# A change to a kernel

A Trainium2 kernel in Tile. Each change is traced through the code before it is run; then its result is given, and at the end why.

## The inputs

From the reference program:

~~~python
D_MODEL = 1024
BATCH = 1
SEQ = 512
DEPTH = 1
N_META = 16
CHUNK = 64
N_PAD = CHUNK - N_META
GLA_HEADS = 4
GLA_DK = 128
GLA_DV = 256
GLA_KEY = GLA_HEADS * GLA_DK
GLA_VAL = GLA_HEADS * GLA_DV
GATE_RANK = 16
GATE_TAU = 16.0
SSM_WIDTH = D_MODEL
SSM_GROUP = 16
SSM_GROUPS = SSM_WIDTH // SSM_GROUP
SSM_STATE = 64
D_FF = 4 * D_MODEL
EPS = 1e-6
Q_END = GLA_KEY
K_END = Q_END + GLA_KEY
V_END = K_END + GLA_VAL
R_END = V_END + GLA_VAL
A_END = R_END + GATE_RANK
U_END = A_END + SSM_WIDTH
G1_END = U_END + D_MODEL
IN_WIDTH = G1_END + D_MODEL
kernel_name = "hybrid_gla_s5_gated_block"
~~~

The reference program's inputs, by name, type and shape:

~~~text
x: float32 [1, 512, 1024]
meta_tokens: float32 [16, 1024]
g_mix_pre: float32 [1, 1024]
w_in: float32 [1, 1024, 6160]
w_gate_up: float32 [1, 16, 512]
b_gate: float32 [1, 512]
gla_norm_g: float32 [1, 4, 256]
w_o_gla: float32 [1, 1024, 1024]
a_re: float32 [1, 64, 64]
a_im: float32 [1, 64, 64]
log_step: float32 [1, 64]
b_re: float32 [1, 64, 64, 16]
b_im: float32 [1, 64, 64, 16]
c_re: float32 [1, 64, 16, 64]
c_im: float32 [1, 64, 16, 64]
d_skip: float32 [1, 1024]
w_glu: float32 [1, 1024, 2048]
b_glu: float32 [1, 2048]
w_out: float32 [1, 1024, 1024]
g_mix_post: float32 [1, 1024]
g_ffn_pre: float32 [1, 1024]
w_ff1: float32 [1, 1024, 4096]
w_ff2: float32 [1, 4096, 1024]
g_ffn_post: float32 [1, 1024]
~~~

## The kernel

This version passes the check below. Parts that the changes do not touch are left out, as marked.

~~~python
from contextlib import ExitStack
from itertools import zip_longest
import concourse.bass as bass
import concourse.tile as tile
from concourse import mybir
from concourse._compat import with_exitstack
from concourse.masks import make_identity
F32 = mybir.dt.float32
F32R = mybir.dt.float32r
I32 = mybir.dt.int32
AF = mybir.ActivationFunctionType
ALU = mybir.AluOpType
PSUM = bass.MemoryType.PSUM
DRAM = bass.MemoryType.DRAM
P = 128
D = 1024
KT = D // P
SEQ = 512
NM = 16
NT = NM + SEQ
HALVES = ((0, 256), (256, NT))
TT = SEQ // P
HEADS = 4
# ... lines 24 to 29 left out
LEAD = 32
TAIL = 56
TAU = 16.0
CH = 64
T8 = 8
NCK = NT // T8
NST = NCK - 1
# ... lines 37 to 41 left out
C_Q, C_K, C_V, C_R, C_A, C_U, C_ZG, C_ZS = 0, 512, 1024, 2048, 3072, 3088, 4112, 5136
@with_exitstack
def hybrid_block(ctx: ExitStack, tc: tile.TileContext, io, out: bass.AP):
    nc = tc.nc
    V, S, G = nc.vector, nc.scalar, nc.gpsimd
    pinned = [False]
    class PE:
        @staticmethod
        def matmul(*args, **kw):
            ins = nc.tensor.matmul(*args, **kw)
            return tc.keep_in_program_order(ins) if pinned[0] else ins
# ... lines 53 to 63 left out
    def mk(pool, shape, dt=F32, tag=None, **kw):
        count[0] += 1
        name = f"{tag or 'x'}_{count[0]}"
        size = 1
        for n in shape[1:]:
            size *= n
        if pool not in lined or size % LINE == 0:
            return pool.tile(shape, dt, tag=tag or name, name=name, **kw)
        t = pool.tile([shape[0], -(-size // LINE) * LINE], dt, tag=tag or name, name=name, **kw)[:, :size]
        if len(shape) == 2:
            return t
        dims = " ".join("abcd"[: len(shape) - 1])
        return t.rearrange(f"p ({dims}) -> p {dims}", **dict(zip("abcd", shape[1:])))
    def f32(t):
        return t.bitcast(F32)
    def pool(name, bufs=1, space=None, stack=None, side="left", padded=False):
        kw = {"side": side} if space is None else {"space": space}
        if space != DRAM:
            kw["reuse_waits"] = "tile"
        made = (stack or ctx).enter_context(tc.tile_pool(name=name, bufs=bufs, **kw))
        if padded:
            lined.append(made)
        return made
    cst = pool("cst", padded=True)
    wp = pool("wp", padded=True)
    dr = pool("dr", space=DRAM)
    ps_mm = pool("ps_mm", bufs=4, space=PSUM)
    ps_sm = pool("ps_sm", bufs=4, space=PSUM)
    cst.tile([P, LEAD], F32, tag="lead", name="lead")
    pool("top", side="right").tile([P, TAIL], F32, tag="tail", name="tail")
    warm = mk(cst, [P, 1], tag="warm")
    V.memset(warm, 1.0)
    epst = mk(cst, [P, 1], tag="epst")
    V.memset(epst, EPS)
    ident = mk(cst, [P, P], tag="ident")
    make_identity(nc, ident)
# ... lines 100 to 107 stand in the diff
        n = ssum.shape[0]
        parts = mk(pl, [n, 4], tag=tag + "_r", bufs=2)
        a, hm, b, hb = (parts[:, i : i + 1] for i in range(4))
        bias, half = epst[:n], -0.5 * EPS
        if more is not None:
            V.tensor_scalar(b, more, 1.0 / D, EPS, op0=ALU.mult, op1=ALU.add)
            V.tensor_scalar(hb, more, -0.5 / D, -0.5 * EPS, op0=ALU.mult, op1=ALU.add)
            bias, half = b, hb
        S.activation(a, ssum, AF.Sqrt, scale=1.0 / D, bias=bias)
        V.tensor_scalar(hm, ssum, -0.5 / D, half, op0=ALU.mult, op1=ALU.add)
        V.reciprocal(y, a)
        V.scalar_tensor_tensor(a, y, hm, y, op0=ALU.mult, op1=ALU.mult)
        return V.scalar_tensor_tensor(y, a, 1.5, y, op0=ALU.add, op1=ALU.mult)
    def rsqrt(y, ms, pl, tag):
        shape = [ms.shape[0], *ms.shape[1:]]
        V.tensor_scalar(y.bitcast(I32), ms.bitcast(I32), -0.5, -550020641.0, op0=ALU.mult, op1=ALU.add)
        a = mk(pl, shape, tag=f"{tag}_a")
        for i in range(3):
            V.tensor_mul(a, y, y)
            V.scalar_tensor_tensor(a, a, 0.5, ms, op0=ALU.mult, op1=ALU.mult)
            V.scalar_tensor_tensor(y, a, -1.5, y, op0=ALU.add, op1=ALU.mult)
    def split_hi(dst, src, scale=1.0):
        S.activation(dst, src, AF.Copy, scale=scale)
    def raw_w(src):
        kt, n = src.shape[0] // P, src.shape[1]
        raw = mk(wp, [P, kt, P], tag="wraw", bufs=3)
        return nc.sync.dma_start(raw[:, :, :n], src.rearrange("(k p) n -> p k n", p=P)), raw
    def split_w_hi(raw):
        hi = mk(wp, [P, raw.shape[1], P], F32R, tag="whi", bufs=3)
        split_hi(hi, raw)
        return hi
    def split_w_lo(raw, hi):
        lo = mk(wp, [P, raw.shape[1], P], F32R, tag="wlo", bufs=3)
        V.tensor_sub(lo, raw, f32(hi))
        return lo
    def split_w(raw):
        hi = split_w_hi(raw)
        return hi, split_w_lo(raw, hi)
    def load_w(src):
        return [split_w(raw_w(src[:, c : c + P])[1]) for c in range(0, src.shape[1], P)]
    def mm3(ps, whi, wlo, xhi, xlo, kt, within=None):
        for k in range(kt):
            if within and k == within[0]:
                within[1]()
            PE.matmul(ps, whi(k), xhi(k), start=(k == 0), stop=False)
            PE.matmul(ps, whi(k), xlo(k), start=False, stop=False)
            last = PE.matmul(ps, wlo(k), xhi(k), start=False, stop=(k == kt - 1))
        return last
    def feat_tile(w, xh, xl, c0, c1, ps, m=P, kt=KT, within=None):
        hi, lo = w
        return mm3(ps, lambda k: hi[:, k, :m], lambda k: lo[:, k, :m], lambda k: xh[:, k, c0:c1], lambda k: xl[:, k, c0:c1], kt, within)
    def turned_tokens(src, n, q, tag):
        pv = bank(tag).rearrange("p (k t) -> p k t", k=4)
        for k in range(4):
            PE.transpose(pv[:, k, :n], src[:, (4 * q + k) * P : (4 * q + k + 1) * P], ident[:n, :n])
        return pv[:, :, :n]
    def transpose_tokens(src, n, hi, lo, col, tag="mm"):
        for q in range(2):
            pv = turned_tokens(src, n, q, tag)
            dst = slice(4 * q, 4 * q + 4)
            split_hi(hi[:, dst, col : col + n], pv)
            V.tensor_sub(lo[:, dst, col : col + n], pv, f32(hi)[:, dst, col : col + n])
    def cmul(pl, orr, oi, ar, ai, br, bi, shape, tag, eng=V, bufs=1):
        ta = mk(pl, shape, tag=tag + "a", bufs=bufs)
        tb = mk(pl, shape, tag=tag + "b", bufs=bufs)
# ... lines 173 to 175 left out
        ta = mk(pl, shape, tag=tag + "a", bufs=bufs)
        tb = mk(pl, shape, tag=tag + "b", bufs=bufs)
# ... lines 178 to 180 left out
    def erot(E, n, m, pl):
# ... lines 182 to 184 left out
        ta = mk(pl, bc, tag="mta")
        tb = mk(pl, bc, tag="epb")
# ... lines 187 to 190 left out
    skept = ExitStack()
    pq = pool("pq", stack=skept, side="right")
    s5 = ExitStack()
    p5 = pool("p5", stack=s5, side="right")
    st5 = ExitStack()
    qc = pool("qc", stack=st5, side="right")
    s1 = ExitStack()
    px = pool("px", stack=s1, padded=True)
    pinned[0] = True
    xh, xl = (mk(px, [P, KT, LINE + SEQ], F32R, tag=t)[:, :, :NT] for t in ("xh", "xl"))
    w_in = io["w_in"][0]
    sg = ExitStack()
    pg = pool("pg", stack=sg)
    ud = mk(dr, [NBLK, GB, HG, T8, NCK], tag="ud")
    scale_rows = []
    def u_took(ps, ut, q, raw=False):
        a = HALVES[q][0]
        src = ps.rearrange("p (c s) -> p s c", s=T8)
        first, n = NM // T8, 32
        parts = [(first + a // T8, 0, n)]
        if q:
            parts.append((0, n, first))
        for to, c, n in parts:
            dst, got = ut[:, :, to : to + n], src[:, :, c : c + n]
            if raw:
                V.tensor_mul(dst, got, scale_rows[0][:, :, to : to + n])
            else:
                S.copy(dst, got)
    def u_half(w, ut, q):
        a, b = HALVES[q]
        ps = bank("mm")
# ... lines 222 to 226 left out
        return mk(pg, shape, tag="ut", bufs=3)
# ... lines 228 to 237 left out
    N = 64
    ab = mk(qc, [P, 3, N], tag="ab")
    tri = mk(pg, [P, TT, P], I32, tag="tri")
    def scratch():
        return mk(pg, [P, TT, P], tag="sc0", bufs=1)
    trif = scratch()
    G.memset(trif, 1.0)
    G.affine_select(out=trif, in_=trif, pattern=[[0, TT], [1, P]], compare_op=ALU.is_ge, fill=0.0, base=0, channel_multiplier=-1)
# ... lines 246 to 249 left out
    class Noted:
        def __init__(self):
            self.ops = []
        def __getattr__(self, name):
            return lambda *args, **kw: self.ops.append(lambda: getattr(V, name)(*args, **kw))
    def sc2(o, i, a, b, op0, op1):
        N_.tensor_scalar(o, i, a, b, op0=op0, op1=op1)
    def fma(o, i, a, c):
        N_.scalar_tensor_tensor(o, i, a, c, op0=ALU.mult, op1=ALU.add)
    def vexp(x, n, tag):
# ... lines 260 to 263 left out
        sc2(k, x, 1.4426950408889634, MAGIC, ALU.mult, ALU.add)
        sc2(k, k, MAGIC, None, ALU.subtract, ALU.bypass)
# ... lines 266 to 268 left out
        for c in (1.3981999507e-3, 8.3334519073e-3, 4.1665795894e-2, 1.6666665459e-1, 5.0000001201e-1):
            N_.scalar_tensor_tensor(e, e, c, r, op0=ALU.add, op1=ALU.mult)
        N_.scalar_tensor_tensor(e, e, 1.0, r, op0=ALU.add, op1=ALU.mult)
        sc2(e, e, 1.0, None, ALU.add, ALU.bypass)
        sc2(k.bitcast(I32), k, 127.0, 8388608.0, ALU.add, ALU.mult)
# ... lines 274 to 282 left out
    th, mag, j, r, r2, sn, cs, t1, t2, t3, ct, sn2, zr, den = (mk(qc, [P, N], tag=t) for t in ("th", "mag", "j", "r", "r2", "sn", "cs", "t1", "t2", "t3", "ct", "sn2", "zr", "den"))
    def denominator():
        N_.tensor_mul(den, are, are)
        N_.tensor_mul(t3, aim, aim)
        N_.tensor_add(den, den, t3)
        N_.reciprocal(den, den)
    def angle():
        sc2(j, th, 0.6366197723675814, MAGIC, ALU.mult, ALU.add)
        sc2(j, j, MAGIC, None, ALU.subtract, ALU.bypass)
# ... lines 292 to 295 left out
    def sine():
        sc2(sn, r2, -1.9515295891e-4, 8.3321608736e-3, ALU.mult, ALU.add)
        N_.tensor_mul(sn, sn, r2)
        N_.scalar_tensor_tensor(sn, sn, -1.6666654611e-1, r2, op0=ALU.add, op1=ALU.mult)
        N_.scalar_tensor_tensor(sn, sn, 1.0, r, op0=ALU.add, op1=ALU.mult)
    def cosine():
        sc2(cs, r2, 2.443315711809948e-5, -1.388731625493765e-3, ALU.mult, ALU.add)
        N_.tensor_mul(cs, cs, r2)
        N_.scalar_tensor_tensor(cs, cs, 4.166664568298827e-2, r2, op0=ALU.add, op1=ALU.mult)
        N_.scalar_tensor_tensor(cs, cs, -0.5, r2, op0=ALU.add, op1=ALU.mult)
        sc2(cs, cs, 1.0, None, ALU.add, ALU.bypass)
    def quadrant():
        sc2(t1, j, 0.25, MAGIC, ALU.mult, ALU.add)
        sc2(t1, t1, MAGIC, None, ALU.subtract, ALU.bypass)
        fma(j, t1, -4.0, j)
        N_.scalar_tensor_tensor(t1, j, -1.0, j, op0=ALU.mult, op1=ALU.max)
        sc2(t2, t1, -1.0, 2.0, ALU.mult, ALU.add)
        N_.tensor_mul(j, j, t2)
        sc2(t1, t1, -1.0, 1.0, ALU.mult, ALU.add)
    def turned_():
        N_.tensor_mul(ct, cs, t1)
        N_.tensor_mul(t2, sn, j)
        N_.tensor_mul(sn2, sn, t1)
        N_.tensor_mul(t3, cs, j)
        N_.tensor_sub(ct, ct, t2)
        N_.tensor_add(sn2, sn2, t3)
    def ratio():
# ... lines 323 to 325 left out
        sc2(zr, lr, -1.0, None, ALU.add, ALU.bypass)
        N_.tensor_mul(t2, li, aim)
        N_.tensor_mul(t1, zr, are)
        N_.tensor_mul(r, li, are)
        N_.tensor_mul(t3, zr, aim)
        N_.tensor_add(t1, t1, t2)
        N_.tensor_sub(r, r, t3)
        N_.tensor_mul(nat[:, FR, :], t1, den)
        N_.tensor_mul(nat[:, FI, :], r, den)
    def eighth():
        for i in range(3):
            N_.tensor_mul(t1, ct, ct)
            N_.tensor_mul(t2, sn2, sn2)
            N_.scalar_tensor_tensor(sn2, ct, 2.0, sn2, op0=ALU.mult, op1=ALU.mult)
            N_.tensor_sub(ct, t1, t2)
            N_.tensor_mul(mag, mag, mag)
        N_.tensor_mul(t1, ct, ct)
        N_.tensor_mul(t2, sn2, sn2)
        N_.tensor_add(t1, t1, t2)
        sc2(t1, t1, -0.5, 1.5, ALU.mult, ALU.add)
        N_.tensor_mul(nat[:, E8R, :], ct, t1)
        N_.tensor_mul(nat[:, E8I, :], sn2, t1)
# ... lines 348 to 361 left out
    sx = ExitStack()
    pxt = pool("pxt", stack=sx, padded=True)
# ... lines 364 to 366 left out
    nc.scalar.dma_start(g8, io["g_cols"])
    xT = mk(pxt, [P, KT, NT], tag="xT")
    rh, rl = (mk(pxt, [P, KT, LINE + SEQ], F32R, tag=t)[:, :, :NT] for t in ("rh", "rl"))
    raws, xts, loaded = [mk(wp, [P, KT, P], tag="wraw", bufs=3) for _ in range(2)], {}, None
    def behind():
        return tc.issue_after(loaded.ins) if loaded else ExitStack()
    def first_w(queue, i, k, n):
        return queue.dma_start(raws[i][:, k : k + n], w_in[k * P : (k + n) * P, C_U + i * P : C_U + (i + 1) * P].rearrange("(k p) n -> p k n", p=P))
# ... lines 375 to 378 left out
    for i, k, n in (("x", 0, 1), ("x", 1, 1), (0, 2, 2), ("x", 2, 2), (1, 2, 2), ("x", 4, 2), (0, 4, 4), (1, 4, 4), ("x", 6, 2)):
        with behind():
            if i == "x":
                loaded = nc.sync.dma_start(xT[:, k : k + n, :256], io["x_cols0"][:, k : k + n])
            else:
                loaded = first_w(nc.sync, i, k, n)
    idle = bank()
    def busy(n, cols=256):
        for _ in range(n):
            PE.matmul(idle[:, :cols], ones[:, :P], ones[:, :cols], start=True, stop=True)
    def x_load(t):
        n = NM if t == TT else P
        xt = mk(pxt, [P, D], tag="xt", bufs=5)
        xts[t] = xt, n
        return nc.sync.dma_start(xt[:n], io["meta_tokens"] if t == TT else io["x"][0, t * P : (t + 1) * P, :])
    early = []
    for kind, i in (("h", 0), ("h", 4), ("a", 0), ("u", 2), ("x", 0), ("x", 1), ("x", 2), ("x", 3), ("x", 4), ("u", 3), ("u", 4), ("w", 0), ("g", 0), ("u", 5), ("c", 0), ("u", 6), ("u", 7)):
        with behind():
            if kind == "x":
                loaded = x_load(i)
            elif kind == "h":
                loaded = nc.sync.dma_start(xT[:, i : i + 4, 256:], io["x_cols1"][:, i : i + 4])
            elif kind == "a":
                loaded = nc.sync.dma_start(ab, io["a_step"])
            elif kind == "w":
                wraw = mk(pg, [P, KT, 16], tag="waraw")
                loaded = nc.sync.dma_start(wraw, w_in[:, C_A : C_A + 16].rearrange("(k p) n -> p k n", p=P))
            elif kind == "g":
                wgu = scratch()[:96].rearrange("p a b -> p (a b)")
                loaded = nc.sync.dma_start(wgu, io["w_gates"])
# ... lines 409 to 411 left out
            else:
                loaded, raw = raw_w(w_in[:, C_U + i * P : C_U + (i + 1) * P])
# ... lines 414 to 417 left out
    rs = mk(pxt, [P, TT + 1], tag="xrs")
    rows = mk(pxt, [P, NT], tag="xrows")
    scale_rows.append(mk(pxt, [P, T8, NCK], tag="xrowp"))
    V, S = InOrder(nc.vector), InOrder(nc.scalar)
# ... lines 422 to 428 left out
    def squared(i):
        xt, n = xts[i]
# ... lines 431 to 435 left out
        S.activation(a, ms, AF.Sqrt, scale=1.0 / D, bias=epst)
# ... lines 437 to 440 left out
        V.scalar_tensor_tensor(y, a, 1.5, y, op0=ALU.add, op1=ALU.mult)
# ... lines 442 to 448 left out
    def rows_of(q, ps):
        a, b = HALVES[q]
        S.copy(rows[:, a:b], ps[:, : b - a])
        src = ps.rearrange("p (c s) -> p s c", s=T8)
# ... lines 453 to 463 left out
    def low(q, ks):
        cols = slice(*HALVES[q])
        for k in ks:
            kk = slice(k, k + 2)
            V.tensor_sub(xl[:, kk, cols], xT[:, kk, cols], f32(xh)[:, kk, cols])
    def raw_product(w, q, ps, within=None):
# ... lines 470 to 482 left out
    w0, w1 = (tuple(mk(wp, [P, KT, P], F32R, tag=t, bufs=3) for t in ("whi", "wlo")) for _ in range(2))
    for k in range(KT):
        taken_raw(k, 0)
        for w, raw in zip((w0, w1), raws):
# ... lines 487 to 590 left out
        S.activation(ga, ga, AF.Exp, scale=-1.0)
        S.activation(ga, ga, AF.Ln, bias=1.0)
# ... lines 593 to 601 left out
    AHEAD = 2
# ... lines 603 to 605 left out
    def early_slot(before, after):
        n = at[0]
        at[0] += 1
        raw = raws[7] if n == 0 else raw_w(dense[n + AHEAD][0])[1]
        hi = split_w_hi(raw)
        for go in (before, after):
# ... lines 612 to 615 left out
            if hi is not None:
                ready[n + AHEAD] = hi, split_w_lo(raw, hi)
                hi = None
# ... lines 619 to 639 left out
    def gate_slot(c0, m, dst, tile_of=None):
# ... lines 641 to 651 left out
        return mk(pg, [P, NT], tag="ut", bufs=3)[:, :SEQ]
# ... lines 653 to 688 left out
        for dst, src in ((Lr, lam[:, 0]), (Li, lam[:, 1])):
# ... lines 690 to 704 left out
        S.activation(CA, CA, AF.Copy, scale=sgn)
# ... lines 706 to 741 left out
    sums = [(1.45, lambda h=h: decay_sums(h)) for h in range(HEADS)]
    for i, (n, c) in enumerate(((1, 1.2), (2, 1.4), (4, 2.4))):
        jobs.append(sums[i])
        jobs.append((c, lambda n=n: chunk_powers(n)))
# ... lines 746 to 775 left out
    class Head:
# ... lines 777 to 861 left out
        def scores(self):
# ... lines 863 to 865 left out
            pv = ps.rearrange("p (t c) -> p t c", t=TT)
            for t in range(TT):
                a, b = t * P, t * P + CH
                PE.matmul(pv[:CH, t, :CH], kin[:, a:b], qin[:, a:b], start=True, stop=True)
                PE.matmul(pv[:CH, t, CH:], kx[:, t, :], qx[:, t, :], start=True, stop=True)
                PE.matmul(pv[CH:, t, CH:], kin[:, b : b + CH], qin[:, b : b + CH], start=True, stop=True)
            V.copy_predicated(sc[:CH], tri[:CH], pv[:CH])
            V.copy_predicated(sc[CH:, :, CH:], tri[CH:, :, CH:], pv[CH:, :, CH:])
        def states(self):
            self.st = []
            for t in range(0, TT, 2):
                pst = bank().rearrange("p (t v) -> p t v", t=2)
                for i in range(t, t + 2):
                    k, v = (self.ktok[:, i - 1, :], self.vtok[:, i - 1, :]) if i else (self.kmeta, self.vmeta)
                    PE.matmul(pst[:, i % 2], k, v, start=True, stop=True)
                for i in range(t, t + 2):
# ... lines 882 to 884 left out
                    else:
                        self.held = V.scalar_tensor_tensor(st, self.st[-1], self.dec[:, i - 1 : i], pst[:, i % 2], op0=ALU.mult, op1=ALU.add)
                    self.st.append(st)
        def outputs(self):
            sc = scb[0]
            oss = mk(pgb, [P, TT], tag="oss", bufs=2)
            ops = [bank().rearrange("p (t v) -> p t v", t=2) for _ in range(2)]
            for t in range(TT):
                po = ops[t // 2][:, t % 2]
                PE.matmul(po, sc[:, t, :], self.vtok[:, t, :], start=True, stop=False)
                PE.matmul(po, self.qg[:, t * P : (t + 1) * P], self.st[t], start=False, stop=True)
            for t in range(TT):
                osq = mk(pgb, [P, DV], tag="osq", bufs=1)
                S.activation(osq, ops[t // 2][:, t % 2], AF.Square, accum_out=oss[:, t : t + 1])
            V.tensor_scalar(oss, oss, 1.0 / DV, EPS, op0=ALU.mult, op1=ALU.add)
            ors = mk(pgb, [P, TT], tag="ors", bufs=2)
            rsqrt(ors, oss, pgb, "orr")
            self.on = mk(pgb, [P, TT, DV], tag="on")
            for t in range(TT):
                S.activation(self.on[:, t], ops[t // 2][:, t % 2], AF.Copy, scale=ors[:, t : t + 1])
        def turn_outputs(self):
            for v in range(2):
                m = 2 * self.h + v
                ps = bank()
                for t in range(TT):
                    PE.transpose(ps[:, t * P : (t + 1) * P], self.on[:, t, v * P : (v + 1) * P], ident)
                oT = mk(pgb, [P, SEQ], tag="oT", bufs=2)
                S.activation(oT, ps, AF.Copy, scale=vecs[:, V_GN + m : V_GN + m + 1])
                nc.gpsimd.dma_start(og_dram[m], oT)
    class Block:
        def __init__(self, blk):
            self.blk = blk
            self.gs = slice(blk * GB, (blk + 1) * GB)
# ... lines 918 to 922 left out
        def tables(self):
# ... lines 924 to 927 left out
            S.copy(self.M2[:, :, 0], CA[:, self.gs])
# ... lines 929 to 931 left out
            for g0 in (0, 4):
                gg = slice(g0, g0 + 4)
# ... lines 934 to 936 left out
                yield
            V.tensor_mul(M1, B, lr)
            yield
# ... lines 940 to 942 left out
            yield
        def turns(self):
            S.copy(d0[:, :, 1:], prm[:, M8 - FR, self.gs].unsqueeze(2).to_broadcast([P, GB, NST - 1]))
            self.E = mk(b5, [P, 2, GB, NST], tag="E")
            S.copy(self.E[:, :, :, :9], E8[:, :, self.gs, :])
# ... lines 948 to 950 left out
            for n in (8, 16, 32):
                yield
                erot(self.E, n, n, b5)
        def kernels(self):
            ps = bank()
            for j in range(GB // 2):
                for e in range(2):
                    g = 2 * j + e
                    PE.matmul(ps[32 * j : 32 * j + 32, e * P : (e + 1) * P], BA[:, self.blk * GB + 2 * j : self.blk * GB + 2 * j + 2, :].rearrange("p g h -> p (g h)"), self.M2[:, g, 0:8, :].rearrange("p l h -> p (l h)"), start=True, stop=True)
            krow = mk(b5, [P, P], tag="krow", bufs=1)
            S.copy(krow, ps[:, :P])
            V.copy_predicated(krow, odd, ps[:, P : 2 * P])
            V.scalar_tensor_tensor(krow[:, :HG], i16, vecs[:, V_D + self.blk : V_D + self.blk + 1], krow[:, :HG], op0=ALU.mult, op1=ALU.add)
            nc.gpsimd.dma_start(kpad[self.gs].rearrange("g h l -> (g h) l")[:, 112:], krow)
        def scan(self):
# ... lines 966 to 971 left out
            def exchanged(src, gg):
                S.copy(vs[:64, gg], src[64:])
                S.copy(vs[64:, gg], src[:64])
            for g0 in range(0, GB, 4):
                ps = bank()
                pv = ps[:, : 4 * NST].rearrange("p (g c) -> p g c", g=4)
                for g in range(4):
                    PE.matmul(pv[:, g], self.M1[:, g0 + g].rearrange("p c n -> p (c n)"), U[:, g0 + g, :NST], start=True, stop=True)
                gg = slice(g0, g0 + 4)
                V.tensor_mul(v[:, gg], pv, E[:, 0, gg])
                exchanged(pv, gg)
# ... lines 983 to 985 left out
            V.tensor_tensor_scan(flat, d0.rearrange("p g c -> p (g c)"), flat, 0.0, op0=ALU.mult, op1=ALU.add)
            yield
            X = self.X = mk(b5, [P, GB, NST], tag="X", bufs=1)
            exchanged(v, slice(0, GB))
# ... lines 990 to 992 left out
        def output(self):
            y = bank()
            yv = y.rearrange("p (j n) -> p j n", j=4)
            for j in range(4):
                for part in range(2):
                    for e in range(2):
                        g = 4 * e + j
                        if part:
# ... lines 1001 to 1003 left out
                        PE.matmul(yv[64 * e : 64 * e + 64, j], a, b, start=(part == 0), stop=(part == 1))
            q = mk(pq, [P, SEQ], tag="q", bufs=1)
            S.activation(q, y, AF.Square, scale=0.044715**0.5)
            V.scalar_tensor_tensor(q, q, 1.0, y, op0=ALU.add, op1=ALU.mult)
            S.activation(q, q, AF.Sigmoid, scale=1.5957691216057308)
            self.q = mk(pq, [P, T8, 4, HG], tag="qt", bufs=1)
            V.tensor_mul(self.q.rearrange("p t j h -> p j t h"), q.rearrange("p (j t h) -> p j t h", j=4, t=T8), yv.rearrange("p j (t h) -> p j t h", t=T8))
        def turn_output(self, last=False):
            ps = bank()
            for i in range(4):
                PE.transpose(ps[:, i * P : (i + 1) * P], self.q[:, 2 * i : 2 * i + 2].rearrange("p t j h -> p (t j h)"), ident)
            if last:
                self.qT = mk(pq, [P, SEQ], tag="qT", bufs=1)
                pv = ps.rearrange("p (i e c) -> p e i c", e=2, c=CH)
                for t in range(2):
                    for e in range(2):
                        dst = self.qT[64 * e : 64 * e + 64].rearrange("p (i t c) -> p t i c", t=2, c=CH)[:, t]
                        (S.copy if t == e else V.tensor_copy)(dst, pv[64 * t : 64 * t + 64, e])
                return
            qT = mk(pq, [P, 4, 2, CH], tag="qT", bufs=1)
            S.copy(qT.rearrange("p i e c -> p (i e c)"), ps)
            for t in range(2):
                for e in range(2):
                    dst = qd[self.blk][64 * e : 64 * e + 64].rearrange("p (i t c) -> p t i c", t=2, c=CH)[:, t]
                    nc.gpsimd.dma_start(dst, qT[64 * t : 64 * t + 64, :, e])
    def r_slot(m):
        def go(w):
            ps = bank("mm")
# ... lines 1032 to 1034 left out
            sg_ = mk(po_, [P, SEQ], tag="rs", bufs=2)
# ... lines 1036 to 1038 left out
            split_hi(ogh[:, m], sg_)
            V.tensor_sub(ogl[:, m], sg_, f32(ogh)[:, m])
        dense.append((cols("w_in", C_R + m * P), go))
    def o_slot(m):
        def go(w):
            ps = bank("mm")
# ... lines 1045 to 1052 left out
        dense.append((cols("w_o_gla", m * P), go))
    heads, blocks = [], [Block(b) for b in range(NBLK)]
    for h in range(HEADS):
        heads.append(Head(h))
# ... lines 1057 to 1068 left out
    first = blocks[0].tables()
    jobs.extend((c, lambda: next(first, None)) for c in (2.6, 1.4, 1.2, 2.6))
    early_slot(2.2, 2.2)
    early_slot(2.2, 100.0)
    assert not jobs and next(first, None) is None
    sga.close()
    sgb = ExitStack()
    pgb = pool("pgb", stack=sgb)
    NS = 80
    metas = [mk(pgb, [NS, DV + P], F32R, tag=f"meta{i}") for i in range(2)]
    for t in metas:
        S.copy(t, scb[0][:NS].rearrange("p a b -> p (a b)")[:, : DV + P])
# ... lines 1081 to 1110 left out
    V, S = nc.vector, nc.scalar
    for b, blk in enumerate(blocks):
# ... lines 1113 to 1147 left out
            last.turn_outputs()
        if b == HEADS:
            sgb.close()
            sg.close()
            so = ExitStack()
            po_ = pool("po", stack=so, padded=True)
            ogh = mk(po_, [P, KT, SEQ], F32R, tag="ogh")
            ogl = mk(po_, [P, KT, SEQ], F32R, tag="ogl")
        next(following, None)
        if b < NBLK - 1:
            slot()
        if this:
            this.scores()
            this.states()
        blocks[b - 1].turn_output()
        next(following, None)
    slot()
    blocks[-1].output()
    slot()
    blocks[-1].turn_output(last=True)
    while at[0] < len(dense):
        slot()
    so.close()
# ... lines 1171 to 1180 stand in the diff
    gl = mk(pgl, [P, KT, SEQ], F32R, tag="gl")
    for m in range(KT):
        if m == NBLK - 1:
            q = blocks[m].qT
        else:
            q = mk(pgl, [P, SEQ], tag="qi", bufs=4)
# ... lines 1187 to 1194 stand in the diff
            ps = bank("mm")
            feat_tile(w, gh, gl, 0, SEQ, ps)
            s_ = mk(pgl, [P, SEQ], tag="ms", bufs=2)
            S.activation(s_, ps, AF.Sigmoid, bias=vecs[:, V_BGLU + 8 + m : V_BGLU + 9 + m])
            zt = mk(pgl, [P, SEQ], tag="zi", bufs=2)
# ... lines 1200 to 1205 stand in the diff
            feat_tile(w, gh, gl, 0, SEQ, ps)
            t = mk(pgl, [P, SEQ], tag="ti", bufs=2)
# ... lines 1208 to 1234 stand in the diff
        return rs
    sf = ExitStack()
    pf = pool("pf", stack=sf, side="right", padded=True)
    hh = mk(pf, [P, KT, SEQ], F32R, tag="hh")
# ... lines 1239 to 1303 stand in the diff
        fv = f[:, 4 * jj : 4 * jj + 4].rearrange("p (j k) t -> p k j t", k=2)
        return fv[:, 0, :, :HT], fv[:, 1, :, :HT], fv[:, 0, :, HT:], fv[:, 1, :, HT:]
    def early_sums(jj):
        a11, a12, a21, a22 = quarters(jj)
        V.tensor_add(s1[:, 2 * jj : 2 * jj + 2], a21, a22)
        V.tensor_sub(a21, a11, a21)
    spw = ExitStack()
    pw2 = pool("pw2", stack=spw)
    def weight_sums(j):
        raw = mk(pw2, [P, 2, D], tag="w2raw", bufs=2)
        nc.gpsimd.dma_start(raw, w2[2 * j * P : (2 * j + 2) * P, :].rearrange("(k p) n -> p k n", p=P))
        t_ = mk(pw2, [P, 4, 512], tag="w2t", bufs=2)
        V.tensor_sub(t_[:, 0], raw[:, 0, 512:], raw[:, 0, :512])
        V.tensor_sub(t_[:, 1], raw[:, 1, 512:], t_[:, 0])
        V.tensor_sub(t_[:, 2], raw[:, 1, 512:], raw[:, 0, 512:])
        V.tensor_sub(t_[:, 3], raw[:, 1, :512], t_[:, 1])
        nc.gpsimd.dma_start(td2[:, j].rearrange("i p n -> p i n"), t_)
    def relu2(m, ps):
        r_ = mk(pff, [P, SEQ], tag="relu", bufs=2)
        S.activation(r_, ps, AF.Relu)
        return V.tensor_mul(f[:, m], r_, r_)
    for w, ps in zip(ws, pss):
        feat_tile(w, hh, hl, 256, 512, ps[:, 256:])
# ... lines 1327 to 1332 stand in the diff
        feat_tile(load_w(w1[:, m * P : (m + 1) * P])[0], hh, hl, 0, SEQ, ps)
        squared = relu2(m, ps)
        if m % 4 == 3:
            early_sums(m // 4)
        while j < NJ and EARLY + j * (MF - EARLY) // NJ <= m:
            with tc.issue_after(squared.ins):
                weight_sums(j)
            j += 1
    spw.close()
    sf.close()
    po_ = pool("pout", side="right", padded=True)
    gff = mk(po_, [P, D], tag="gff")
    hts = [mk(po_, [P, D], tag=f"h{t}") for t in range(TT)]
    cs_ = [mk(po_, [P, D], tag=f"c{t}") for t in range(TT)]
    p5 = [mk(po_, [P, 512], tag=f"p5{t}") for t in range(2)]
    X, Y, Z = ([bank(tag) for _ in range(2)] for tag in ("sm", "sm", "mm"))
    later = []
    def operands(a, b, jj):
        raw = mk(wp, [P, 2, 512], tag="wraw", bufs=3)
        nc.sync.dma_start(raw, b)
        bh, bl = (mk(wp, [P, 2, 512], F32R, tag=t, bufs=3) for t in ("whi", "wlo"))
        halved = S.activation(bh, raw, AF.Copy)
        if later and jj % 2:
            with tc.issue_after(halved.ins):
                nc.scalar.dma_start(*later.pop(0))
        V.tensor_sub(bl, raw, f32(bh))
        ah, al = (mk(pff, [P, 2, HT], F32R, tag=t, bufs=3) for t in ("fh", "fl"))
        split_hi(ah, a)
        V.tensor_sub(al, a, f32(ah))
        return ah, al, bh, bl
    def step(acc, t, ops, first, last):
        ah, al, bh, bl = ops
        ts_ = slice(t * P, (t + 1) * P)
        for q in range(2):
            for i, (a, b) in enumerate(((ah, bh), (ah, bl), (al, bh))):
                PE.matmul(acc[t], a[:, q, ts_], b[:, q, :], start=first and q == 0 and i == 0, stop=last and q == 1 and i == 2, skip_group_check=True)
    def b_of(k, n):
        return lambda jj: w2.rearrange("(j k p) n -> k p j n", k=2, p=P)[k, :, 2 * jj : 2 * jj + 2, n * 512 : (n + 1) * 512]
    def t_of(i):
        return lambda jj: td2[i - 1, 2 * jj : 2 * jj + 2].rearrange("j p n -> p j n")
    def a_of(i):
        return lambda jj: quarters(jj)[i]
    def s1_of(jj):
        return s1[:, 2 * jj : 2 * jj + 2]
    def product(acc, a, b, first, beside=None, last=False, closes=False):
        held = []
        for jj in range(NJ // 2):
            ops = operands(a(jj), b(jj), jj)
            if beside:
                beside(jj)
            if last and jj >= NJ // 2 - 2:
                held.append(ops)
                continue
            for t in range(2):
                step(acc, t, ops, first and jj == 0, jj == NJ // 2 - 1)
        return held
    def take(dst, acc):
        for t in range(2):
            S.copy(dst[t], acc[t])
    def to_s2(jj):
        a11 = quarters(jj)[0]
        V.tensor_sub(a11, s1_of(jj), a11)
    def to_s4(jj):
        a11, a12 = quarters(jj)[:2]
        V.tensor_sub(a12, a12, a11)
    left, right = slice(0, 512), slice(512, D)
    sm = [mk(po_, [P, 2], tag=f"ffacc{t}") for t in range(TT)]
    def half(t, n, src):
        ns = slice(n * 512, (n + 1) * 512)
        squares(po_, sm[t], 1 - n, src)
        V.tensor_mul(cs_[t][:, ns], src, gff[:, ns])
    def store(t):
        rs = row_scale(po_, sm[t], "ff")
        for n in range(2):
            ns = slice(n * 512, (n + 1) * 512)
            V.scalar_tensor_tensor(cs_[t][:, ns], cs_[t][:, ns], rs, hts[t][:, ns], op0=ALU.mult, op1=ALU.add)
            for i, queue in enumerate((nc.sync, nc.scalar if t == 3 else nc.gpsimd)):
                queue.dma_start(out[0].rearrange("(c t) d -> t c d", t=T8)[2 * t + i, :, ns], cs_[t][i * CH : (i + 1) * CH, ns])
# ... lines 1411 to 1413 left out
    later.append((gff, io["g_ffn_post"][0].partition_broadcast(P)))
    later.extend((hts[t], h_dram[t]) for t in range(TT))
    product(Y, s1_of, t_of(1), True, to_s2)
    take(p5, Y)
    product(X, a_of(0), t_of(2), False)
    take([c[:, right] for c in cs_[:2]], X)
    product(Z, a_of(1), b_of(1, 0), True, closes=True)
    for t in range(2):
        V.tensor_add(cs_[t][:, left], cs_[t][:, left], Z[t])
    product(X, a_of(2), t_of(3), False, to_s4)
    take([c[:, right] for c in cs_[2:]], X)
    for t in range(2):
        V.tensor_add(cs_[2 + t][:, right], cs_[2 + t][:, right], p5[t])
        half(2 + t, 1, cs_[2 + t][:, right])
        half(t, 0, cs_[t][:, left])
    product(Y, a_of(1), b_of(1, 1), False, closes=True)
    for t in range(2):
        V.tensor_add(cs_[t][:, right], cs_[t][:, right], Y[t])
        half(t, 1, cs_[t][:, right])
        store(t)
    held = product(X, a_of(3), t_of(4), False, last=True)
    for t in range(2):
        for i, ops in enumerate(held):
            step(X, t, ops, False, i == len(held) - 1)
        half(2 + t, 0, X[t])
        store(2 + t)
def laid_out(np, given):
# ... lines 1441 to 1447 stand in the diff
    ct = [m.transpose(2, 0, 1).reshape(64, 1024) for m in (cr, ci)]
    for name, (one, two) in (("b_cols", bt), ("c_cols", ct)):
        rows[name] = np.stack([np.concatenate([one, two]), np.concatenate([two, one])])
    tokens = np.concatenate([a["x"][0], a["meta_tokens"]]).T.reshape(8, P, NT).transpose(1, 0, 2)
    rows["x_cols0"], rows["x_cols1"] = tokens[:, :, :256], tokens[:, :, 256:]
# ... lines 1453 to 1461 stand in the diff
    import numpy as np
    import concourse.bacc as bacc
    from concourse.bass_utils import run_bass_kernel_spmd
    nc = bacc.Bacc("TRN2", target_bir_lowering=False, num_devices=1)
    arrays, io = {}, {}
    for name, a in laid_out(np, inputs).items():
        a = np.ascontiguousarray(a)
        arrays[f"in_{name}_dram"] = a
        io[name] = nc.dram_tensor(f"in_{name}_dram", a.shape, mybir.dt.from_np(a.dtype), kind="ExternalInput").ap()
    shape, dtype = _OUTS[0]
    res = nc.dram_tensor("out_0_dram", shape, mybir.dt.from_np(np.dtype(dtype)), kind="ExternalOutput").ap()
    with tile.TileContext(nc) as tc:
        hybrid_block(tc, io, res)
    r = run_bass_kernel_spmd(nc, [arrays], core_ids=[0])
    return r.results[0]["out_0_dram"]
~~~

## The check

Each version is built for the chip and then run in the instruction-level simulator with its race detector on. The run must end, and the outputs must be finite and agree with the reference within bounds. A version can fail by a data race, a semaphore race, a deadlock, NaN or inf, wrong values, a read of memory that it has not written, or a refusal by the build. The simulator fills memory that was never written with NaN and refuses most reads of bytes that still belong to an earlier tile. Tile gives a tile its slot at its first write; tiles of one tag take their slots in the order in which the code first writes them, while other ready work may be reordered; a deadlock over slots is found when the kernel is built. The race detector takes semaphore waits and drains, with what follows from them, as order. Queue order serves between TensorE's matmuls and transposes, except in the row-tile case below; on another engine it does not order a compute instruction's write after an earlier compute instruction's read, whatever the distance. It also counts as data races, when nothing orders them, two engines on one PSUM bank and 32-partition quadrant, reads included; two matmuls from different row tiles of one tiling mode into one bank and quadrant; and two Pool instructions in which different Q7 cores both read or both write the same 16 partitions, the cores being counted from each operand's start partition. A wait on an engine's compute instruction covers its earlier compute instructions. Most reads of SBUF or PSUM bytes last written under another tensor's name are refused, padding included.

## Change 1, to the kernel above

~~~diff
--- before.py
+++ after.py
@@ -100,8 +100,8 @@
     sgn = mk(cst, [P, 1], tag="sgn")
     G.memset(sgn[:64], 1.0)
     G.memset(sgn[64:], -1.0)
-    vecs = mk(cst, [P, 36], tag="vecs")
-    V_GN, V_BGLU, V_BGATE, V_D = 0, 8, 24, 28
+    vecs = mk(cst, [P, 44], tag="vecs")
+    V_GN, V_BGLU, V_BGATE, V_D, V_GF = 0, 8, 24, 28, 36
     def bank(tag="sm"):
         return mk(ps_mm if tag == "mm" else ps_sm, [P, 512], tag=tag)
     def root(y, ssum, pl, tag, more=None):
@@ -1171,10 +1171,22 @@
     sb5.close()
     s5.close()
     s1.close()
+    HT = SEQ // 2
+    A11, A12, A22, S2, S3, S4, S1 = range(7)
+    ORDER = (A11, A12, S1, S2, S4, S3, A22)
     sw = ExitStack()
     pw = pool("pw", stack=sw, padded=True)
-    mh = mk(pw, [P, KT, SEQ], F32R, tag="mh")
-    ml = mk(pw, [P, KT, SEQ], F32R, tag="ml")
+    ah, al = {}, {}
+    for i in ORDER:
+        for side in (ah, al):
+            side[i] = mk(pw, [P, 4, HT], F32R, tag="aq", bufs=14)
+    def b_slot():
+        return [mk(pw, [P, 4, 512], F32R, tag=t, bufs=3) for t in ("bh", "bl")]
+    b1, b2_, b5_ = (b_slot() for _ in range(3))
+    w_out = io["w_out"][0]
+    tdo = mk(dr, [3, 4, P, 512], tag="tdo")
+    swo = ExitStack()
+    pwo = pool("pwo", stack=swo, padded=True)
     sgl = ExitStack()
     pgl = pool("pgl", stack=sgl, side="right", padded=True)
     gh = mk(pgl, [P, KT, SEQ], F32R, tag="gh")
@@ -1187,8 +1199,38 @@
             nc.gpsimd.dma_start(q, qd[m])
         split_hi(gh[:, m], q)
         V.tensor_sub(gl[:, m], q, f32(gh)[:, m])
+    def split_to(hi, lo, src):
+        split_hi(hi, src)
+        V.tensor_sub(lo, src, f32(hi))
+    def out_weights(j):
+        raw = mk(pwo, [P, 2, D], tag="woraw", bufs=1)
+        nc.gpsimd.dma_start(raw, w_out[2 * j * P : (2 * j + 2) * P, :].rearrange("(k p) n -> p k n", p=P))
+        w11, w12, w21, w22 = (raw[:, k, n : n + 512] for k in range(2) for n in (0, 512))
+        t1, t2, t3, t4 = (mk(pgl, [P, SEQ], tag="qi", bufs=4) for _ in range(4))
+        V.tensor_sub(t1, w12, w11)
+        V.tensor_sub(t2, w22, t1)
+        V.tensor_sub(t3, w22, w12)
+        V.tensor_sub(t4, w21, t2)
+        for (hi, lo), src in ((b1, w11), (b2_, w21), (b5_, t1)):
+            split_to(hi[:, j], lo[:, j], src)
+        for i, t in enumerate((t2, t3, t4)):
+            nc.gpsimd.dma_start(tdo[i, j], t)
+    def mixed(c, i, src):
+        m = src.rearrange("p (h t) -> p h t", h=2)
+        if i == 0:
+            split_to(ah[A11][:, c], al[A11][:, c], m[:, 0])
+            return
+        e, o = mixed.even, m
+        split_to(ah[A12][:, c], al[A12][:, c], o[:, 0])
+        split_to(ah[A22][:, c], al[A22][:, c], o[:, 1])
+        V.tensor_add(o[:, 1], e[:, 1], o[:, 1])
+        V.tensor_sub(e[:, 1], e[:, 0], e[:, 1])
+        V.tensor_sub(e[:, 0], o[:, 1], e[:, 0])
+        V.tensor_sub(o[:, 0], o[:, 0], e[:, 0])
+        for n, part in ((S1, o[:, 1]), (S2, e[:, 0]), (S4, o[:, 0]), (S3, e[:, 1])):
+            split_to(ah[n][:, c], al[n][:, c], part)
     wg = io["w_glu"][0]
-    for c in range(0, D, 256):
+    for c4, c in enumerate(range(0, D, 256)):
         ss_ = []
         for i, w in enumerate(load_w(wg[:, D + c : D + c + 256])):
             m = c // P + i
@@ -1200,6 +1242,8 @@
             nc.sync.dma_start(zt, zs[m])
             V.tensor_mul(s_, s_, zt)
             ss_.append(s_)
+        if c4 == 3:
+            out_weights(3)
         for i, w in enumerate(load_w(wg[:, c : c + 256])):
             m = c // P + i
             ps = bank("mm")
@@ -1208,27 +1252,19 @@
             nc.sync.dma_start(t, td[m])
             V.scalar_tensor_tensor(ss_[i], ps, vecs[:, V_BGLU + m : V_BGLU + m + 1], ss_[i], op0=ALU.add, op1=ALU.mult)
             V.tensor_add(ss_[i], ss_[i], t)
-            split_hi(mh[:, m], ss_[i])
-            V.tensor_sub(ml[:, m], ss_[i], f32(mh)[:, m])
+            mixed.even = ss_[0].rearrange("p (h t) -> p h t", h=2)
+            mixed(c4, i, ss_[i])
+        if c4 < 3:
+            out_weights(c4)
     sgl.close()
+    swo.close()
     skept.close()
     h_dram = mk(dr, [TT, P, D], tag="hd")
-    gpost = mk(pw, [P, D], tag="gpost")
-    gffn = mk(pw, [P, D], tag="gffn")
-    nc.scalar.dma_start(gpost, io["g_mix_post"][0].partition_broadcast(P))
-    nc.scalar.dma_start(gffn, io["g_ffn_pre"][0].partition_broadcast(P))
-    woh = mk(pw, [P, KT, D], F32R, tag="woh")
-    wol = mk(pw, [P, KT, D], F32R, tag="wol")
-    for k in range(KT):
-        raw = mk(wp, [P, D], tag="wraw", bufs=3)
-        nc.sync.dma_start(raw, io["w_out"][0][k * P : (k + 1) * P, :])
-        split_hi(woh[:, k], raw)
-        V.tensor_sub(wol[:, k], raw, f32(woh)[:, k])
     def squares(pl, acc, i, src):
         junk = mk(pl, [P, 512], tag="junk", bufs=2)
         S.activation(junk, src, AF.Square, accum_out=acc[:, i : i + 1])
-    def sums(pl, tag):
-        return mk(pl, [P, 2], tag=tag + "acc", bufs=2)
+    def sums(pl, tag, bufs=2):
+        return mk(pl, [P, 2], tag=tag + "acc", bufs=bufs)
     def row_scale(pl, acc, tag):
         rs = mk(pl, [P, 1], tag=tag + "rs", bufs=2)
         root(rs, acc[:, 1:2], pl, tag, more=acc[:, 0:1])
@@ -1239,65 +1275,121 @@
     hl = mk(pf, [P, KT, SEQ], F32R, tag="hl")
     spt = ExitStack()
     pt = pool("pt", stack=spt, side="right", padded=True)
-    def w_out_passes(t, pss, order):
+    gpost = mk(pt, [P, D], tag="gpost")
+    nc.scalar.dma_start(gpost, io["g_mix_post"][0].partition_broadcast(P))
+    Yo, Xo = ([bank("mm") for _ in range(2)] for _ in range(2))
+    Zo = [bank() for _ in range(2)]
+    def out_product(acc, i, b, t, first=False):
         ts_ = slice(t * P, (t + 1) * P)
-        for k, n in order:
-            ns = slice(n * 512, (n + 1) * 512)
-            PE.matmul(pss[n], mh[:, k, ts_], woh[:, k, ns], start=(k == 0), stop=False)
-            PE.matmul(pss[n], mh[:, k, ts_], wol[:, k, ns], start=False, stop=False)
-            PE.matmul(pss[n], ml[:, k, ts_], woh[:, k, ns], start=False, stop=(k == KT - 1))
-            yield
-    def h_rows(t, pss):
-        xt = mk(pt, [P, D], tag="xt", bufs=2)
+        for k in range(4):
+            for n, (x_, w_) in enumerate(((ah[i], b[0]), (ah[i], b[1]), (al[i], b[0]))):
+                PE.matmul(acc[t], x_[:, k, ts_], w_[:, k], start=first and k == 0 and n == 0, stop=k == 3 and n == 2, skip_group_check=True)
+    def later_b(src):
+        hi, lo = b_slot()
+        for jj in range(2):
+            raw = mk(wp, [P, 2, 512], tag="wraw", bufs=3)
+            nc.sync.dma_start(raw, src(jj))
+            split_to(hi[:, 2 * jj : 2 * jj + 2], lo[:, 2 * jj : 2 * jj + 2], raw)
+        return hi, lo
+    def sums_of(i):
+        return lambda jj: tdo[i, 2 * jj : 2 * jj + 2].rearrange("j p n -> p j n")
+    w22_of = lambda jj: w_out.rearrange("(j k p) n -> k p j n", k=2, p=P)[1, :, 2 * jj : 2 * jj + 2, 512:]
+    sides = slice(0, 512), slice(512, D)
+    accs = [sums(pt, "wo", 4) for _ in range(TT)]
+    xts_ = {}
+    def row_tile():
+        return f32(mk(pw, [P, 4, HT], F32R, tag="aq", bufs=14)).rearrange("p a b -> p (a b)")
+    def rows_x(t):
+        xt = xts_[t] = mk(pt, [P, D], tag="xt", bufs=2)
         for i in range(2):
             nc.sync.dma_start(xt[i * CH : (i + 1) * CH], io["x"][0].rearrange("(c t) d -> t c d", t=T8)[2 * t + i])
-        acc = sums(pt, "wo")
-        ht = mk(pt, [P, D], tag="ht", bufs=2)
-        for n in range(2):
-            ns = slice(n * 512, (n + 1) * 512)
-            squares(pt, acc, n, pss[n])
-            V.tensor_mul(ht[:, ns], pss[n], gpost[:, ns])
-        rs = row_scale(pt, acc, "wo")
+    def out_half(t, n, i, src=None):
+        dst = rows_[t][:, sides[n]]
+        src = dst if src is None else src
+        squares(pt, accs[t], i, src)
+        V.tensor_mul(dst, src, gpost[:, sides[n]])
+    def h_rows(t):
+        ht, xt = rows_[t], xts_[t]
+        rs = row_scale(pt, accs[t], "wo")
         hn = mk(pt, [P, D], tag="hn", bufs=2)
         acc = sums(pt, "hn")
         for n in range(2):
-            ns = slice(n * 512, (n + 1) * 512)
-            V.scalar_tensor_tensor(ht[:, ns], ht[:, ns], rs, xt[:, ns], op0=ALU.mult, op1=ALU.add)
-            squares(pt, acc, n, ht[:, ns])
-            V.tensor_mul(hn[:, ns], ht[:, ns], gffn[:, ns])
+            V.scalar_tensor_tensor(ht[:, sides[n]], ht[:, sides[n]], rs, xt[:, sides[n]], op0=ALU.mult, op1=ALU.add)
+            squares(pt, acc, n, ht[:, sides[n]])
         nc.gpsimd.dma_start(h_dram[t], ht)
         rs = row_scale(pt, acc, "hn")
-        V.tensor_scalar(hn[:, :512], hn[:, :512], rs, None, op0=ALU.mult)
-        S.activation(hn[:, 512:], hn[:, 512:], AF.Copy, scale=rs)
+        V.tensor_scalar(hn[:, :512], ht[:, :512], rs, None, op0=ALU.mult)
+        S.activation(hn[:, 512:], ht[:, 512:], AF.Copy, scale=rs)
         return hn
-    hns = []
-    for t in range(TT):
-        pss = [bank("mm") for _ in range(2)]
-        order = [(k, n) for n in range(2) for k in range(KT)]
-        if t == 0:
-            order = [(k, n) for k in range(KT) for n in range(2)]
-        for i, _ in enumerate(w_out_passes(t, pss, order)):
-            if i == 2 and t >= 2:
-                transpose_tokens(hns[t - 2], P, hh, hl, (t - 2) * P, "sm")
-        hns.append(h_rows(t, pss))
-    EARLY = 3
+    def turn_rows(t):
+        col = slice(t * P, (t + 1) * P)
+        for q in range(2):
+            pv = turned_tokens(hns[t], P, q, "sm")
+            for k in range(4):
+                kk = 4 * q + k
+                g = vecs[:, V_GF + kk : V_GF + kk + 1]
+                S.activation(hh[:, kk, col], pv[:, k], AF.Copy, scale=g)
+                V.scalar_tensor_tensor(hl[:, kk, col], pv[:, k], g, f32(hh)[:, kk, col], op0=ALU.mult, op1=ALU.subtract)
+    hns, rows_ = {}, {}
+    for t in range(2):
+        out_product(Xo, A11, b1, t, True)
+    for t in range(2):
+        rows_[t] = row_tile()
+        S.copy(rows_[t][:, sides[0]], Xo[t])
+    b6 = later_b(sums_of(0))
+    for t in range(2):
+        out_product(Zo, A12, b2_, t, True)
+        V.tensor_add(rows_[t][:, sides[0]], rows_[t][:, sides[0]], Zo[t])
+        out_half(t, 0, 0)
+        rows_x(t)
+    b3 = later_b(w22_of)
+    rows_[2], rows_[3] = row_tile(), row_tile()
+    for t in range(2):
+        out_product(Yo, S1, b5_, t, True)
+    p5o = row_tile()
+    for t in range(2):
+        S.copy(p5o[:, sides[t]], Yo[t])
+    b7 = later_b(sums_of(1))
+    for t in range(2):
+        out_product(Xo, S2, b6, t)
+        S.copy(rows_[t][:, sides[1]], Xo[t])
+    b4 = later_b(sums_of(2))
+    for t in range(2):
+        out_product(Yo, S4, b3, t)
+        V.tensor_add(rows_[t][:, sides[1]], rows_[t][:, sides[1]], Yo[t])
+        out_half(t, 1, 1)
+        hns[t] = h_rows(t)
+    for t in range(2):
+        out_product(Xo, S3, b7, t)
+        S.copy(rows_[2 + t][:, sides[1]], Xo[t])
+    for t in range(2):
+        V.tensor_add(rows_[2 + t][:, sides[1]], rows_[2 + t][:, sides[1]], p5o[:, sides[t]])
+        out_half(2 + t, 1, 0)
+        rows_x(2 + t)
+    for t in range(2):
+        out_product(Xo, A22, b4, t)
+        turn_rows(t)
+        out_half(2 + t, 0, 1, Xo[t])
+        hns[2 + t] = h_rows(2 + t)
+    EARLY = 4
     w1 = io["w_ff1"][0]
     w2 = io["w_ff2"][0]
-    ws = load_w(w1[:, : EARLY * P])
+    ws = load_w(w1[:, : 3 * P])
+    kept_w = [t[:, :2].rearrange("p a (k n) -> p (a k) n", n=P) for t in b_slot()]
+    raw = raw_w(w1[:, 3 * P : EARLY * P])[1]
+    split_to(*kept_w, raw)
+    ws.append(kept_w)
     pss = [bank("mm") for _ in ws]
     for i, (w, ps) in enumerate(zip(ws, pss)):
-        within = None
-        if i == EARLY - 1:
-            within = (4, lambda: transpose_tokens(hns[3], P, hh, hl, 3 * P, "sm"))
+        within = (6, lambda: turn_rows(3)) if i == 2 else None
         feat_tile(w, hh, hl, 0, 256, ps[:, :256], within=within)
-        if i == 0:
-            transpose_tokens(hns[2], P, hh, hl, 2 * P, "sm")
+        if i == 1:
+            turn_rows(2)
     spt.close()
     sw.close()
     pff = pool("pff", padded=True)
     f = mk(pff, [P, MF, SEQ], tag="f")
     NJ = MF // 2
-    HT = SEQ // 2
     s1 = mk(pff, [P, NJ, HT], tag="s1")
     td2 = mk(dr, [4, NJ, P, 512], tag="t2d")
     def quarters(jj):
@@ -1327,6 +1419,7 @@
     pinned[0] = False
     for m, ps in enumerate(pss):
         relu2(m, ps)
+    early_sums(0)
     j = 0
     for m in range(EARLY, MF):
         ps = bank("mm")
@@ -1441,7 +1534,7 @@
     a = {name: np.asarray(given[name]) for name in _INS + _LAID}
     ar, ai, br, bi, cr, ci = (a[name][0] for name in ("a_re", "a_im", "b_re", "b_im", "c_re", "c_im"))
     step = np.broadcast_to(a["log_step"][0], (64, 64))
-    rows = {"vecs": np.concatenate([a[n][0].reshape(-1, P) for n in ("gla_norm_g", "b_glu", "b_gate", "d_skip")]).T}
+    rows = {"vecs": np.concatenate([a[n][0].reshape(-1, P) for n in ("gla_norm_g", "b_glu", "b_gate", "d_skip", "g_ffn_pre")]).T}
     rows["a_step"] = np.stack([np.concatenate([m.T, m]) for m in (ar, ai)] + [np.concatenate([step, step.T])], axis=1)
     rows["b_rows"] = np.stack([m.reshape(64, 64, 2, 8).transpose(2, 0, 3, 1).reshape(P, 8, 64) for m in (br, bi)], axis=1)
     bt = [m.transpose(1, 0, 2).reshape(64, 1024) for m in (br, bi)]
@@ -1453,9 +1546,9 @@
     rows["w_gates"] = np.concatenate([a["w_gate_up"][0]] * 6)
     rows["g_cols"] = a["g_mix_pre"][0].reshape(8, P).T
     return {**{name: a[name] for name in _INS}, **rows}
-_LAID = ["g_mix_pre", "w_gate_up", "gla_norm_g", "b_glu", "b_gate", "d_skip", "a_re", "a_im", "log_step", "b_re", "b_im", "c_re", "c_im"]
+_LAID = ["g_mix_pre", "g_ffn_pre", "w_gate_up", "gla_norm_g", "b_glu", "b_gate", "d_skip", "a_re", "a_im", "log_step", "b_re", "b_im", "c_re", "c_im"]
 _INS = [
-    "x", "meta_tokens", "w_in", "w_o_gla", "w_glu", "w_out", "g_mix_post", "g_ffn_pre", "w_ff1", "w_ff2", "g_ffn_post",
+    "x", "meta_tokens", "w_in", "w_o_gla", "w_glu", "w_out", "g_mix_post", "w_ff1", "w_ff2", "g_ffn_post",
 ]
 _OUTS = [((1, SEQ, D), "float32")]
 def kernel(**inputs):
~~~

### Trace

1. Hunks in order.
- `vecs` grows from 36 to 44 columns, with `V_GF = 36`.
- `mh`/`ml` become 14 `aq` tiles. New are three `bh`/`bl` slot pairs, DRAM `tdo` and pool `pwo`.
- `split_to`, `out_weights` (tags `woraw`, `qi`) and `mixed` are added. The GLU loop calls them.
- `woh`, `wol` and `gffn` go. `gpost` moves to `pt`.
- The four-row-tile product becomes seven half products in `Xo`, `Yo` (mm banks) and `Zo` (sm banks).
- `turn_rows` applies the gain. `EARLY` becomes 4, with the fourth weight in a `b_slot`. `early_sums(0)` is added.
- `g_ffn_pre` moves into `vecs`.

2. Host layout: are columns 36..43 the gain? The 36 old columns end with `d_skip` at 28..35. `g_ffn_pre` adds 1024/128 = 8 columns, giving 44. `g_ffn_pre` leaves `_INS`, and its only printed device reader was the removed `gffn`. The DMA that fills `vecs` is among the omitted lines. The offsets agree.

3. `mixed`: are values overwritten before use? For i=0 only A11 is split, from even half 0. For i=1, A12 and A22 are split first. Then o1 = e1+o1 = S1, e1 = e0-e1 = S3, e0 = S1-A11 = S2, o0 = A12-S2 = S4. Each right side still holds the needed value. `ms` has two buffers, and both tiles of a pair live until the second call ends. Chunk index c4 holds rows 2c4 and 2c4+1, the same pair as `out_weights(j)` loads. All four chunks of all 14 tiles are written before a product reads them.

4. Weights: t1 = B12-B11, t2 = B22-t1, t3 = B22-B12, t4 = B21-t2. Products:
- X = A11·B11, copied left. Z = A12·B21 is added, giving C11.
- Y = S1·t1, copied to `p5o`.
- X += S2·t2, copied right. Y += S4·B22, then added, giving C12.
- X += S3·t3, copied to rows 2,3 right; `p5o` is added, giving C22.
- X += A22·t4, giving C21 with the sign already turned.

`sums_of(0)`, `(1)` and `(2)` match t2, t3 and t4. The algebra closes.

5. PSUM: can a later `start=False` overwrite? Only `first and k == 0 and n == 0` starts a group. Each accumulator fills one whole bank, `Xo` and `Yo` use four mm banks, and no other start enters them. Evacuation by ScalarE does not alter the bits, according to the Trainium skill's PSUM page, so the resumed X and Y groups add. `Zo` takes two of the four sm banks and is read before `turn_rows` needs sm. `pss` asks for four mm banks: Y ends after S4, and X after each `out_half`. No read of X depends on `pss`.

6. `aq` slots: the 15th and 16th tiles are rows 0 and 1, first written after both A11 products, so A11 hi and lo are free. `p5o` is written next; A12 hi and lo are free by then. Rows 2 and 3, although created before `p5o`, are first written after S3. No cycle appears. A row tile is 4·256 = 1024 words, equal to D. Left halves of rows 2,3 are written from X before `h_rows` reads them.

7. `bh`/`bl`, three slots: b1, b2_, b5_ in 0,1,2. b6 follows A11 into 0, b3 follows A12 into 1, b7 follows S1 into 2, b4 follows S2 into 0. `kept_w` can follow b3, finished after S4. Every write comes after the last product of the displaced pair. `tdo` is a tracked tile, so its loads follow its stores.

8. `pt` rotation: `hn` has two buffers. h_rows(2) follows turn_rows(0), and h_rows(3) follows turn_rows(1). `xt` rows 2,3 follow h_rows(0),(1). `woacc` has four buffers for four tiles. Columns written are 0 then 1 for every t. These rotations close.

9. `turn_rows`: VectorE reads one PSUM tensor `pv[:, k]`, an SBUF tensor and a [P,1] scalar, which is legal. It writes pv·g - hh, the low part. Columns 0:256 exist before the first `feat_tile`. turn_rows(2) runs after i=1, and turn_rows(3) within i=2 at k=6, both before columns 256:512 are read. `early_sums(0)` uses f[0..3], all written with EARLY = 4, and the m loop then reaches m=7 for sums 1.

10. Space at the GLU loop: pw 14·4096 + 6·8192 = 106496; `pwo` 8192; `pgl` 32768 + 8192 + 12288 = 53248; `pq` 6144; `wp` 36864. The sum is 210944. Usable is about 212,800, leaving about 1,900. The printed `cst` and `top` tiles are lead 128, tail 224 and ident 512, plus `vecs`, `warm`, `epst`, `sgn` padded to `LINE`, whose value is omitted. With 128-byte lines they total about 1504. Whether `ones` sits in `cst` is not printed. The total is tight; no printed line exceeds the limit.

11. Lifetime of `kept_w`: it comes from `mk(pw, ...)`, and `sw.close()` runs before the second loop `feat_tile(w, hh, hl, 256, 512, ...)`. Does anything overwrite it first? `pff` starts at the same left offset. If tags lie in creation order, f covers bytes 0..65535, s1 65536..81919 and relu 81920..86015. If `kept_w` takes slot 1, it is at 65536 (hi) and 90112 (lo). s1 is first written by `early_sums(0)`, which needs f[3], which needs the last matmul on `kept_w`. The `fh`/`fl` writes are later still. Bytes and order survive under that layout. Whether the builder refuses a tile read after its pool has closed is not shown in printed lines.

12. Forecast: the algebra, slots and banks hold. The riskiest access is the second-half read of `kept_w` after `sw.close()`. On the data side it closes because s1 waits for f[3]. A build refusal there, or over the last 2 KiB of SBUF, is the leading alternative. No printed line makes either certain, so a pass is somewhat likelier.

Verdict before the run: it passes the check (chance of passing: 60 in 100).

### Result

The version passed the check.

## Why change 1 passed

A near version read memory that it had not written, or went out of bounds:

~~~text
RuntimeError: Attempt to read data for sbuf tensor s1_1041_6143 (id: 828) accessed memory that's potentially conflicting with
  - bh_968_5645 (line 71, id: 767)
~~~

From that version to this one:

~~~diff
--- before.py
+++ after.py
@@ -1420,4 +1420,5 @@
     for m, ps in enumerate(pss):
         relu2(m, ps)
+    early_sums(0)
     j = 0
     for m in range(EARLY, MF):
~~~

The weakest place is the first writer of `s1[:, 0:2]`. `early_sums(jj)` writes `s1[:, 2 * jj : 2 * jj + 2]`, and the loop calls it at `m % 4 == 3` with `m // 4`. With `EARLY = 4`, `range(EARLY, MF)` first meets that test at m = 7, so the loop starts with sums 1. Before the change `EARLY = 3` let m = 3 make sums 0. The added `early_sums(0)`, placed after `relu2` has filled f[0..3], supplies those two blocks and also turns `a21` into A11 - A21.

The near version differs only by that call. `product(Y, s1_of, t_of(1), True, to_s2)` then reads `s1_of(0)` with no writer under the name `s1`. The message names exactly this: a read of `s1_1041_6143` meets bytes of `bh_968_5645`. The addresses fit if tags lie in creation order: `f` takes 65536 bytes, so `s1` starts at 65536 of `pff`, where the second `bh` slot of `pw` began (57344 + 8192). Which source tile of `bh` was last there is likely, not named.

The deciding rule is the check's: most reads of SBUF or PSUM bytes last written under another tensor's name are refused, and the read of `s1_of(0)` is one of them. On a chip the near version would take stale weights and the unsubtracted `a21`, giving wrong numbers; not run.

The trace in hindsight. The forecast was right. Step 9 decided it: `early_sums(0)` uses f[0..3], and the loop reaches m=7 for sums 1. It did not follow the block to its reader `s1_of(0)`, and step 12 ranked `kept_w` as riskier. Recounted: 210944 bytes, about 1,900 left, and 65536 for `s1` under the assumed layout. The pass settles step 10's doubt about space, where `LINE` and `ones` are left out, and step 11's doubt whether a tile may be read after `sw.close()`. Step 2 rested on the omitted load of `vecs`, and step 11 on an assumed layout.

To carry over. When a change moves the start of a loop whose body fires on a residue of the index, list the firings that are lost and check that each block they wrote still has a writer under its own name before its first read.
